# Pooling and convolution mixer, two-choice mixture of experts, layer norms

A Trainium2 kernel in raw Bass, and a series of changes to it. Each change is traced through the code, then its result is given.

The kernel turns 576 tokens into channel-major form, projects and mixes them with a pooling and a convolution branch, normalises them, and routes each token to two of 32 experts. For every 64-row expert tile the vector engine builds a one-hot matrix, the tensor engine gathers the rows and runs the expert's products, and the scalar and vector engines empty PSUM. The sync engine loads expert weights into a ring of three slots inside `blocks`, and the GPSIMD engine adds each finished tile into `sums_dram` with an accumulating indirect DMA. A closing layer norm reads the sums back into `total`, builds rows of `normed` on the vector, scalar and GPSIMD engines, and stores them. Order between engines comes from hand-written semaphores, which are also used for waits between instructions of one engine.

## The inputs

The reference program's inputs, by name, type and shape:

~~~text
x_prompt: float32 [1, 512, 1024]
x_sample: float32 [8, 8, 1024]
state_pool: float32 [8, 15, 512]
state_conv: float32 [8, 2, 512]
w_in: float32 [1024, 2048]
w_pool_map: float32 [4, 128, 128]
pool_scale: float32 [512]
conv_w: float32 [3, 512]
w_out: float32 [1024, 1024]
ln1_g: float32 [1024]
ln1_b: float32 [1024]
w_group: float32 [1024, 4]
b_group: float32 [4]
w_expert: float32 [1024, 32]
b_expert: float32 [32]
w1: float32 [32, 1024, 512]
w3: float32 [32, 1024, 512]
w2: float32 [32, 512, 1024]
ln2_g: float32 [1024]
ln2_b: float32 [1024]
~~~

## The kernel

This version passes the check below. Parts that the changes do not touch are left out, as marked.

~~~python
from contextlib import ExitStack
import concourse.bass as bass
from concourse import mybir
F32 = mybir.dt.float32
BF16 = mybir.dt.bfloat16
I32 = mybir.dt.int32
ALU = mybir.AluOpType
ACT = mybir.ActivationFunctionType
AX = mybir.AxisListType
P = 128
D = 1024
KD = D // P
SEQ = 512
NB, NS = 8, 8
T = SEQ + NB * NS
HALF = T // 2
NT = 5
ROWS = [P, P, P, P, NB * NS]
DP = 512
NG = DP // P
HIST, CHIST = 15, 2
PV = HIST + SEQ
VEXT = PV + NB * (HIST + NS)
PU = CHIST + SEQ
UEXT = PU + NB * (CHIST + NS)
VTAIL = HIST * (1 + NB)
UTAIL = CHIST * (1 + NB)
EG, EPG = 4, 8
E = EG * EPG
NR = EG + E
F = 512
KF = F // P
SLOTS = 64
XTILES = (2 * T) // SLOTS
TILES = E + XTILES
NQ = (T - 1) // SLOTS
ALPHA = 2.0 ** 0.25
EPS = 1e-5
RING = 3
BLK = KD * F
FH = F // 2
DH = D // 2
KH = KD // 2
BH, BY, BX, BXT, BHT = range(5)
def build(nc, x_prompt, x_sample, state_pool, state_conv, w_in, w_pool_map, pool_scale, conv_w, w_out,
# ... lines 46 to 48 left out
    with ctx:
        def sb(name, shape, dt=F32):
            return ctx.enter_context(nc.sbuf_tensor(name, shape, dt))
        def sem(name):
            return ctx.enter_context(nc.semaphore(name))
        sums_dram = nc.dram_tensor("expert_sums", (T + SLOTS, D), F32).ap()
        x_tok = sb("x_tok", [P, NT, D])
        blocks = sb("blocks", [P, 9, BLK])
        io = sb("io", [P, 6, D])
        equal = sb("equal", [P, 2 * NT, SLOTS])
        w_router = sb("w_router", [P, KD, NR])
        b_router = sb("b_router", [P, NR])
        ln1 = sb("ln1", [P, 2, D])
        ident = sb("ident", [P, P])
        before = sb("before", [P, P], BF16)
        ones = sb("ones", [P, P], BF16)
        iota = sb("iota", [P, SLOTS])
        rev = sb("rev", [P, EPG])
        edges = sb("edges", [P, NQ])
        tokval = sb("tokval", [P, NT])
        pad_row = sb("pad_row", [P, 1])
        chan = sb("chan", [P, NG, 4])
        w_map = sb("w_map", [P, NG, P])
        logits = sb("logits", [P, NT, NR])
        stats = sb("stats", [P, 2, 6])
        mv = sb("mv", [P, 2])
        rstd = sb("rstd", [P, NT, 2])
        std = sb("std", [P, 1])
        eps = sb("eps", [P, 2])
        gates = sb("gates", [P, NT, 2])
        rel = sb("rel", [P, 2 * NT])
        slot_row = sb("slot_row", [P, TILES], I32)
        slot_gate = sb("slot_gate", [P, TILES])
        scatter_idx = sb("scatter_idx", [P, 1], I32)
        extra = sb("extra", [1, XTILES + 1], I32)
        w1_slot = [blocks[:, b, :].rearrange("p (k f) -> p k f", k=KD) for b in (0, 3, 7)]
        w3_slot = [blocks[:, b, :].rearrange("p (k f) -> p k f", k=KD) for b in (1, 4, 8)]
        w2_slot = [blocks[:, b, :].rearrange("p (k d) -> p k d", k=KF) for b in (2, 5, 6)]
# ... lines 87 to 121 left out
            def take(*shape):
                n = 1
                for s in shape:
                    n *= s
                a = next(a for a in areas if a[0] + n <= a[1])
                a[0] += n
                v = io_flat[:, a[0] - n:a[0]]
                names = ["a", "b", "c", "d"][:len(shape)]
                if len(shape) > 1:
                    v = v.rearrange(f"p ({' '.join(names)}) -> p {' '.join(names)}",
                                    **dict(zip(names[1:], shape[1:])))
                return v
# ... lines 134 to 140 left out
        past_pos = take(NT * 2, NQ)
        g_hot, g_tmp, g_exp = take(NT, EG), take(NT, EG), take(NT, EG)
        e_val, e_tmp = take(NT, EPG), take(NT, EPG)
        e_hot = take(NT, 2, EPG)
        top = take(4, NT)
        best = take(NT)
        lift = take(NT)
        cnt, further, upto, first = take(E), take(E), take(E), take(E)
        pos, quot, base, expert, tile_no, col = [take(NT * 2) for _ in range(6)]
        hot_col = io_flat[:, 0:640].rearrange("p (a c) -> p a c", a=10)
        hot_tile = io_flat[:, 640:640 + 10 * TILES].rearrange("p (a c) -> p a c", a=10)
        slot_val = io_flat[:, 1140:1140 + 20 * TILES].rearrange("p (a b c) -> p a b c", a=10, b=2)
        over = io_flat[:, 2140:2140 + XTILES * E].rearrange("p (a e) -> p a e", a=XTILES)
        over_n = take(XTILES)
        SHARED = 2
        head = blocks[:, 0:3, :].rearrange("p a b -> p (a b)")
        total = head[:, 0:NT * D].rearrange("p (j d) -> p j d", j=NT)
        normed = head[:, NT * D:NT * 2 * D].rearrange("p (j d) -> p j d", j=NT)
        ln2 = head[:, NT * 2 * D:NT * 2 * D + 2 * D].rearrange("p (a d) -> p a d", a=2)
        ps = ctx.enter_context(nc.psum_tensor("ps", [P, 8, 512], F32))
        x_loaded = [sem(f"x_loaded{j}") for j in range(NT)]
        value_loaded = [sem(f"value_loaded{c}") for c in range(NG)]
        win_loaded = [sem(f"win_loaded{c}") for c in range(1, 4)]
        wout_loaded = [sem(f"wout_loaded{h}") for h in range(2)]
        rows_loaded = sem("rows_loaded")
        router_loaded = sem("router_loaded")
        ln1_loaded = sem("ln1_loaded")
        consts_made = sem("consts_made")
        fills_made = sem("fills_made")
        tile_padded = sem("tile_padded")
        x_turned = sem("x_turned")
        xT_act, xT_dve = sem("xT_act"), sem("xT_dve")
        rows_turned = sem("rows_turned")
        rows_kept = sem("rows_kept")
# ... lines 175 to 183 left out
        var_ready, std_ready = sem("var_ready"), sem("std_ready")
        x1_turned = sem("x1_turned")
        x1T_act, x1T_dve = sem("x1T_act"), sem("x1T_dve")
        logits_done, logits_kept = sem("logits_done"), sem("logits_kept")
        diff_ready, exp_ready = sem("diff_ready"), sem("exp_ready")
        mask_ready = sem("mask_ready")
        pos_done, count_done = sem("pos_done"), sem("count_done")
        table_rhs_ready = sem("table_rhs_ready")
        table_done, table_ready = sem("table_done"), sem("table_ready")
        extra_ready = sem("extra_ready")
        w1_loaded = [sem(f"w1_loaded{u}") for u in range(RING)]
        w3_loaded = [sem(f"w3_loaded{u}") for u in range(RING)]
        w2_loaded = [sem(f"w2_loaded{u}") for u in range(RING)]
        matched, rel_moved = sem("matched"), sem("rel_moved")
        loads_due = sem("loads_due")
        hot_ready = sem("hot_ready")
        fetched, xe_kept = sem("fetched"), sem("xe_kept")
        xe_turned, xeT_ready = sem("xe_turned"), sem("xeT_ready")
        h_done, silu_ready, h_ready = sem("h_done"), sem("silu_ready"), sem("h_ready")
        h_turned, hT_ready = sem("h_turned"), sem("hT_ready")
        y_done, ylo_kept, yhi_kept = sem("y_done"), sem("ylo_kept"), sem("yhi_kept")
        index_ready, issued = sem("index_ready"), sem("issued")
        scattered = sem("scattered")
        ln2_loaded = sem("ln2_loaded")
        total_loaded = [sem(f"total_loaded{j}") for j in range(NT)]
        bias_ready, centred = sem("bias_ready"), sem("centred")
        gained = sem("gained")
        dve_out, pool_out = sem("dve_out"), sem("pool_out")
        out_stored = sem("out_stored")
        step = sem("step")
        block = ctx.enter_context(nc.Block())
        def wait(eng, semaphore, value):
            if not (isinstance(value, int) and value == 0):
                eng.wait_ge(semaphore, value)
        turn_banks = [4, 5, 0, 1, 2, 3, 4, 5, 2, 3]
        def token_rows(tensor_prompt, tensor_sample, j):
            if j < NT - 1:
                return tensor_prompt[0, j * P:(j + 1) * P, :]
            return tensor_sample.rearrange("b s d -> (b s) d")
        @block.sync
        def _(sp):
            win = w_in.rearrange("(p k) c -> p k c", k=KD)
            wout = w_out.rearrange("(j p) d -> p j d", p=P)
            def load_x(j):
                sp.dma_start(x_tok[0:ROWS[j], j, :], token_rows(x_prompt, x_sample, j)).then_inc(x_loaded[j], 16)
            def load_values(c):
                sp.dma_start(win_a[:, :, c * P:(c + 1) * P], win[:, :, c * P:(c + 1) * P]).then_inc(value_loaded[c], 16)
            for j in range(3):
                load_x(j)
# ... lines 233 to 249 left out
            sp.dma_start(ln1[:, 1, :], ln1_b.partition_broadcast(P)).then_inc(ln1_loaded, 16)
            def load_w1(u, e):
                load_in(w1_slot[u], w1, e, w1_loaded[u])
            def load_w3(u, e):
                load_in(w3_slot[u], w3, e, w3_loaded[u])
            def load_in(slot, w, e, loaded):
                src = w[e] if isinstance(e, int) else w[bass.DynSlice(e, 1)].rearrange("e d f -> (e d) f")
                sp.dma_start(slot.rearrange("p (g c) f -> p g c f", g=2),
                             src.rearrange("(g p c) f -> p g c f", g=2, c=KH)).then_inc(loaded, 16)
            def load_w2(u, e):
                sp.dma_start(w2_slot[u], expert_w2(e)).then_inc(w2_loaded[u], 16)
            def expert_w2(e):
                src = w2[e] if isinstance(e, int) else w2[bass.DynSlice(e, 1)].rearrange("e f d -> (e f) d")
                return src.rearrange("(k p) d -> p k d", p=P)
            load_w1(0, 0)
            load_w3(0, 0)
            load_w2(0, 0)
            sp.wait_ge(in_done, 4)
            sp.dma_start(win_a, win[:, :, 3 * DP:4 * DP]).then_inc(win_loaded[1], 16)
            load_w1(1, 1)
            load_w3(1, 1)
            sp.wait_ge(in_done, 8)
            sp.dma_start(win_b, win[:, :, DP:2 * DP]).then_inc(win_loaded[2], 16)
            sp.wait_ge(in_done, 12)
            sp.dma_start(win_a, wout[:, :, 0:512]).then_inc(wout_loaded[0], 16)
            sp.wait_ge(in_done, 16)
            sp.dma_start(win_b, wout[:, :, 512:D]).then_inc(wout_loaded[1], 16)
            sp.wait_ge(in_dve, 8)
            sp.wait_ge(utail_kept, NG)
            sp.wait_ge(tail_stored, 64)
            load_w2(1, 1)
            load_w2(2, 2)
            sp.wait_ge(out_done, 2 * NT - 1)
            load_w1(2, 2)
            load_w3(2, 2)
            def load_tile(u, n, seq):
                b = (u - 1) % RING
                before, own = (n + 1) * 16 if u else n * 16, (n + 1) * 16
                sp.wait_ge(h_done, seq - 2)
                sp.sem_inc(loads_due, 1)
                sp.wait_ge(w3_loaded[b], before)
                sp.sem_inc(loads_due, 1)
                load_w1(u, seq)
                sp.wait_ge(w2_loaded[b], before)
                sp.sem_inc(loads_due, 1)
                load_w3(u, seq)
                sp.wait_ge(y_done, seq - 2)
                sp.sem_inc(loads_due, 1)
                sp.wait_ge(w1_loaded[u], own)
                sp.sem_inc(loads_due, 1)
                load_w2(u, seq)
            with sp.Fori(1, E // RING) as n:
                for u in range(RING):
                    load_tile(u, n, n * RING + u)
            for e in range(E // RING * RING, E):
                load_tile(e % RING, e // RING, e)
            sp.wait_ge(extra_ready, 1)
            n_extra = sp.value_load(extra[0:1, XTILES:XTILES + 1], min_val=0, max_val=XTILES)
            with sp.If(n_extra > 0):
                sp.wait_ge(y_done, E - 2)
                e = sp.value_load(extra[0:1, 0:1], min_val=0, max_val=E - 1)
                load_w1(2, e)
                load_w3(2, e)
                load_w2(2, e)
            with sp.If(n_extra > 1):
                with sp.Fori(1, n_extra) as v:
                    sp.wait_ge(y_done, v + E)
                    e = sp.value_load(extra[0:1, bass.DynSlice(v, 1)], min_val=0, max_val=E - 1)
                    load_w1(2, e)
                    load_w3(2, e)
                    load_w2(2, e)
            sp.wait_ge(y_done, E - 1)
            sp.dma_start(ln2[:, 0, :], ln2_g.partition_broadcast(P)).then_inc(ln2_loaded, 16)
            sp.dma_start(ln2[:, 1, :], ln2_b.partition_broadcast(P)).then_inc(ln2_loaded, 16)
            sp.wait_ge(scattered, n_extra * 16 + 16 * E)
            for j in range(NT):
                r = ROWS[j]
                sp.dma_start(total[0:r, j], sums_dram[j * P:j * P + r]).then_inc(total_loaded[j], 16)
            for j in (0, 2, 1, 3, 4):
                if j < SHARED:
                    sp.wait_ge(pool_out, j + 1)
                else:
                    sp.wait_ge(dve_out, j - SHARED + 1)
                sp.dma_start(token_rows(y_prompt, y_sample, j), normed[0:ROWS[j], j, :]).then_inc(out_stored, 16)
            sp.wait_ge(out_stored, 16 * NT)
        @block.tensor
        def _(pe):
            x_view = x_tok[:, :, :].rearrange("p j (q k) -> p j k q", k=KD)
            pe.wait_ge(consts_made, 1)
            def turn_x(j):
                r = ROWS[j]
                pe.wait_ge(x_loaded[j], 16)
                for h in range(2):
                    if j >= 3:
                        pe.wait_ge(xT_dve if h else xT_act, (1, 3)[j - 3])
                    b = turn_banks[(2 * j + h) ]
                    for i in range(4):
                        mm = pe.transpose(ps[:, b, i * r:(i + 1) * r], x_view[0:r, j, 4 * h + i, :], ident[0:r, 0:r])
                    mm.then_inc(x_turned, 1)
            for j in range(3):
                turn_x(j)
            def turn_rows():
                pe.wait_ge(rows_loaded, 80)
                for g in range(NG):
                    mm = pe.transpose(ps[:, 6, g * 120:(g + 1) * 120], pool_rows[0:120, g * P:(g + 1) * P],
                                      ident[0:120, 0:120])
                mm.then_inc(rows_turned, 1)
                for g in range(NG):
                    pe.transpose(ps[:, 7, g * 4:(g + 1) * 4], chan_rows[0:4, g * P:(g + 1) * P], ident[0:4, 0:4])
                    mm = pe.transpose(ps[:, 7, 16 + g * 16:32 + g * 16], conv_rows[0:16, g * P:(g + 1) * P],
                                      ident[0:16, 0:16])
                mm.then_inc(rows_turned, 1)
            def project(c):
                part, g = c // NG, c % NG
                if part == 0:
                    pe.wait_ge(value_loaded[g], 16)
                elif g == 0:
                    pe.wait_ge(win_loaded[part - 1], 16)
                if c in (2, 3) or 4 <= c < 10:
                    pe.wait_ge(in_act, c - 1)
                elif c >= 10:
                    pe.wait_ge(in_dve, c - 9)
                w = (win_a, win_b)[part % 2]
                for h in range(2):
                    if c == 0 and h:
                        turn_x(3)
                        turn_x(4)
                    if c == 0:
                        pe.wait_ge(xT_act, (3, NT)[h])
                        pe.wait_ge(xT_dve, (3, NT)[h])
                    for k in range(KD):
                        mm = pe.matmul(ps[:, 2 * (c % 2) + h, 0:HALF], w[:, k, g * P:(g + 1) * P],
                                       xT[:, k, h * HALF:(h + 1) * HALF], start=(k == 0), stop=(k == KD - 1))
                mm.then_inc(in_done, 1)
            def pool_map(g):
                pe.wait_ge(pooled_ready, g + 1)
                if g:
                    pe.wait_ge(map_kept, g)
                else:
                    pe.wait_ge(rows_kept, 2)
                for h in range(2):
# ... lines 391 to 393 left out
            def turn_tail(tail, n):
                for g in range(NG):
                    pe.transpose(ps[0:n, 4, g * P:(g + 1) * P], tail[:, g, 0:n], ident[:, :])
                    mm = pe.transpose(ps[0:NB * n, 5, g * P:(g + 1) * P], tail[:, g, n:n + NB * n], ident[:, :])
                mm.then_inc(tail_turned, 1)
# ... lines 399 to 428 left out
            def out_project_samples():
                j, o = NT - 1, 2 * (NT - 1)
                pe.wait_ge(out_kept, o - 3)
                for k in range(KD):
                    for h in range(2):
                        mm = pe.matmul(ps[64 * h:64 * h + 64, o % 4, :], mixT[:, k, SEQ:T], (win_a, win_b)[h][:, k, :],
                                       start=(k == 0), stop=(k == KD - 1))
                mm.then_inc(out_done, 1)
            def turn_x1(j):
                r = ROWS[j]
                pe.wait_ge(x1_ready, j + 1)
                if j:
                    pe.wait_ge(x1T_act, j)
                    pe.wait_ge(x1T_dve, j)
                else:
                    pe.wait_ge(tail_kept, 2)
                for k in range(KD):
# ... lines 446 to 478 left out
            for i in range(NT):
                for j in range(i + 1):
                    mm = pe.matmul(ps[:, 5, i * E:(i + 1) * E], before[:, :] if j == i else ones[:, :], mask[:, j, :],
                                   start=(j == 0), stop=(j == i))
            mm.then_inc(pos_done, 1)
# ... lines 484 to 486 left out
            def fetch(seq, i):
                pe.wait_ge(hot_ready, seq + 1)
                for j in range(NT):
                    for g in range(2):
                        mm = pe.matmul(ps[64 * g:64 * g + 64, BX, :], hot[i][:, j, :], x_tok[:, j, g * DH:(g + 1) * DH],
                                       start=(j == 0), stop=(j == NT - 1))
                mm.then_inc(fetched, 1)
            def turn_tile(seq):
                pe.wait_ge(xe_kept, seq + 1)
                v = xe.rearrange("p (q c) -> p c q", c=KH)
                for c in range(KH):
                    mm = pe.transpose(ps[:, BXT, c * P:(c + 1) * P], v[:, c, :], ident[:, :])
                mm.then_inc(xe_turned, 1)
            def hidden(u, n, seq):
                pe.wait_ge(w1_loaded[u], n * 16 + 16)
                pe.wait_ge(w3_loaded[u], n * 16 + 16)
                pe.wait_ge(xeT_ready, seq + 1)
                for k in range(KD):
# ... lines 505 to 509 left out
            def turn_hidden(seq):
                pe.wait_ge(h_ready, seq + 1)
                for c in range(2):
                    mm = pe.transpose(ps[:, BHT, c * P:(c + 1) * P], h_rows[:, c * P:(c + 1) * P], ident[:, :])
                mm.then_inc(h_turned, 1)
            def down(u, n, seq):
                pe.wait_ge(w2_loaded[u], n * 16 + 16)
                wait(pe, ylo_kept, seq)
                wait(pe, yhi_kept, seq)
                pe.wait_ge(hT_ready, seq + 1)
                for k in range(KF):
# ... lines 521 to 552 left out
                    tile(u, n, n * RING + u, (u + 1) % RING)
            tile(0, E // RING, E - 2, 1)
            tile(1, E // RING, E - 1, None)
            pe.wait_ge(extra_ready, 1)
            n_extra = pe.value_load(extra[0:1, XTILES:XTILES + 1], min_val=0, max_val=XTILES)
            with pe.If(n_extra > 0):
                with pe.Fori(0, n_extra) as v:
                    fetch(v + E, 2)
                    turn_tile(v + E)
                    tile(2, v + E // RING, v + E, None)
        @block.scalar
        def _(act):
            def copy(out, in_, **kw):
                return nc.scalar.activation(out, in_, ACT.Copy, **kw)
            for j in range(NT):
                r = ROWS[j]
                act.wait_ge(x_turned, 2 * j + 1)
                copy(xT[:, 0:4, j * P:j * P + r],
                     ps[:, turn_banks[(2 * j) ], 0:4 * r].rearrange("p (k t) -> p k t", k=4)).then_inc(xT_act, 1)
            def keep_values(g):
                act.wait_ge(in_done, g + 1)
                if g >= 2:
                    act.wait_ge(pooled_ready, g - 1)
                    act.wait_ge(vtail_kept, g - 1)
                b = 2 * (g % 2)
                v = vext[g % 2]
                copy(v[:, HIST:HIST + HALF], ps[:, b, 0:HALF])
                copy(v[:, HIST + HALF:PV], ps[:, b + 1, 0:SEQ - HALF])
                copy(v[:, PV:VEXT].rearrange("p (b t) -> p b t", b=NB)[:, :, HIST:],
                     ps[:, b + 1, SEQ - HALF:HALF].rearrange("p (b t) -> p b t", b=NB)).then_inc(in_act, 1)
            def keep_map(g):
                act.wait_ge(map_done, g + 1)
                nc.scalar.activation(mixT[:, g, 0:HALF], ps[:, 6, 0:HALF], ACT.Identity, scale=chan[:, g, 3:4])
                nc.scalar.activation(mixT[:, g, HALF:T], ps[:, 7, 0:HALF], ACT.Identity,
                                     scale=chan[:, g, 3:4]).then_inc(map_kept, 1)
            def keep_c(g):
                act.wait_ge(in_done, NG + g + 1)
                b = 2 * (g % 2)
                copy(mixT[:, NG + g, 0:HALF], ps[:, b, 0:HALF])
                copy(mixT[:, NG + g, HALF:T], ps[:, b + 1, 0:HALF]).then_inc(in_act, 1)
# ... lines 593 to 617 left out
            def keep_x1T(j):
                r = ROWS[j]
                act.wait_ge(x1_turned, 2 * j + 1)
                if j:
                    act.wait_ge(logits_done, j)
                copy(x1T[:, 0:4, 0:r], ps[:, 4, 0:4 * r].rearrange("p (k t) -> p k t", k=4)).then_inc(x1T_act, 1)
            def deviation(n, r, eps_):
                act.wait_ge(var_ready, n + 1)
                nc.scalar.activation(std[0:r, :], mv[0:r, 1:2], ACT.Sqrt, bias=eps_[0:r, :]).then_inc(std_ready, 1)
# ... lines 627 to 640 left out
            def silu_of(seq):
                act.wait_ge(h_done, seq + 1)
                nc.scalar.activation(silu, ps[:, BH, 0:FH], ACT.Silu).then_inc(silu_ready, 1)
            def keep_xe(seq):
                act.wait_ge(fetched, seq + 1)
                copy(xe, ps[:, BX, :]).then_inc(xe_kept, 1)
            def keep_xeT(seq):
                act.wait_ge(xe_turned, seq + 1)
                copy(xeT, ps[:, BXT, :].rearrange("p (c s) -> p c s", c=KH)).then_inc(xeT_ready, 1)
            def keep_y(u, seq, left):
                wait(act, scattered, left * 16)
                act.wait_ge(y_done, seq + 1)
                copy(ye[u][0:SLOTS, 0:DH], ps[0:SLOTS, BY, :]).then_inc(ylo_kept, 1)
            def tile(u, seq, left):
                silu_of(seq)
                keep_xe(seq + 1)
                keep_xeT(seq + 1)
                keep_y(u, seq, left)
# ... lines 659 to 665 left out
            tile(0, E - 2, E - 4)
            silu_of(E - 1)
            keep_y(1, E - 1, E - 3)
            act.wait_ge(extra_ready, 1)
            n_extra = act.value_load(extra[0:1, XTILES:XTILES + 1], min_val=0, max_val=XTILES)
            with act.If(n_extra > 0):
                with act.Fori(0, n_extra) as v:
                    keep_xe(v + E)
                    keep_xeT(v + E)
                    silu_of(v + E)
                    keep_y(2, v + E, v + E)
            for j in range(NT):
                r = ROWS[j]
                deviation(NT + j, r, eps[:, 1:2])
                if j < SHARED:
                    act.wait_ge(bias_ready, j + 1)
                    nc.scalar.activation(normed[0:r, j, :], total[0:r, j, :], ACT.Identity, bias=rstd[0:r, j, 1:2],
                                         scale=rstd[0:r, j, 0:1]).then_inc(centred, 1)
        @block.gpsimd
        def _(pool):
            g = nc.gpsimd
            g.memset(ident[:, :], 0.0).then_inc(fills_made, 1)
            g.memset(before[:, :], 1.0).then_inc(fills_made, 1)
            pool.wait_ge(fills_made, 2)
            g.affine_select(out=ident[:, :], in_=ident[:, :], compare_op=ALU.not_equal, fill=1.0, base=0,
                            pattern=[[-1, P]], channel_multiplier=1).then_inc(consts_made, 1)
            g.affine_select(out=before[:, :], in_=before[:, :], compare_op=ALU.is_gt, fill=0.0, base=0,
                            pattern=[[1, P]], channel_multiplier=-1)
            for i in range(2):
                g.memset(vext[i][:, 0:HIST], 0.0)
# ... lines 696 to 705 left out
            g.iota(tokval[:, :], [[P, NT]], base=1, channel_multiplier=1,
                   allow_small_or_imprecise_dtypes=True).then_inc(fills_made, 1)
            pool.wait_ge(fills_made, 4)
            g.memset(tokval[64:P, NT - 1:NT], 0.0).then_inc(consts_made, 1)
            pool.wait_ge(consts_made, 2)
            for c in range(NG):
                v = vext[c % 2]
                pool.wait_ge(in_act, c + 1)
                g.tensor_copy(vtail[:, c, 0:HIST], v[:, PV - HIST:PV])
                pool.wait_ge(pooled_ready, c + 1)
                g.tensor_copy(vtail[:, c, HIST:VTAIL].rearrange("p (b t) -> p b t", b=NB),
                              v[:, PV:VEXT].rearrange("p (b t) -> p b t", b=NB)[:, :, NS:]).then_inc(vtail_kept, 1)
            for c in range(NG):
                pool.wait_ge(in_dve, c + 1)
                v = vext[c % 2]
                g.tensor_copy(utail[:, c, 0:CHIST], v[:, PU - CHIST:PU])
                g.tensor_copy(utail[:, c, CHIST:UTAIL].rearrange("p (b t) -> p b t", b=NB),
                              v[:, PU:UEXT].rearrange("p (b t) -> p b t", b=NB)[:, :, NS:]).then_inc(utail_kept, 1)
            def add_outputs(u, seq):
                wait(pool, scattered, seq * 16)
                g.tensor_copy(scatter_idx[0:SLOTS, :],
                              slot_row[0:SLOTS, bass.DynSlice(seq, 1)]).then_inc(index_ready, 1)
                pool.wait_ge(index_ready, seq + 1)
                pool.wait_ge(ylo_kept, seq + 1)
                pool.wait_ge(yhi_kept, seq + 1)
                pool.sem_inc(issued, 1)
                g.indirect_dma_start(out=sums_dram[:, :],
                                     out_offset=bass.IndirectOffsetOnAxis(ap=scatter_idx[0:SLOTS, 0:1], axis=0),
                                     in_=ye[u][0:SLOTS, :], in_offset=None, bounds_check=last_row,
                                     oob_is_err=True, compute_op=ALU.add).then_inc(scattered, 16)
            last_row = pool.to_reg(T + SLOTS - 1)
            pool.wait_ge(table_ready, 1)
            pool.wait_ge(x1_stored, 16 * NT)
            for seq in range(RING):
                add_outputs(seq, seq)
            with pool.Fori(1, E // RING) as n:
                for u in range(RING):
                    add_outputs(u, n * RING + u)
            add_outputs(0, E - 2)
            add_outputs(1, E - 1)
            pool.wait_ge(extra_ready, 1)
            n_extra = pool.value_load(extra[0:1, XTILES:XTILES + 1], min_val=0, max_val=XTILES)
            with pool.If(n_extra > 0):
                with pool.Fori(0, n_extra) as v:
                    add_outputs(2, v + E)
            pool.wait_ge(ln2_loaded, 32)
            for j in range(SHARED):
                row = normed[0:ROWS[j], j, :]
                pool.wait_ge(centred, j + 1)
                g.tensor_tensor(row, row, ln2[0:ROWS[j], 0, :], ALU.mult).then_inc(gained, 1)
                pool.wait_ge(gained, j + 1)
                g.tensor_tensor(row, row, ln2[0:ROWS[j], 1, :], ALU.add).then_inc(pool_out, 1)
        @block.vector
        def _(dve):
            v = nc.vector
            steps = [0]
            deviations = [0]
            def settled(ins):
                steps[0] += 1
                ins.then_inc(step, 1)
                dve.wait_ge(step, steps[0])
            v.memset(x_tok[ROWS[NT - 1]:P, NT - 1, :], 0.0).then_inc(tile_padded, 1)
            for j in range(NT):
                r = ROWS[j]
                dve.wait_ge(x_turned, 2 * j + 2)
                v.tensor_copy(xT[:, 4:8, j * P:j * P + r],
                              ps[:, turn_banks[(2 * j + 1) ], 0:4 * r].rearrange("p (k t) -> p k t", k=4)
                              ).then_inc(xT_dve, 1)
            dve.wait_ge(rows_turned, 1)
            v.tensor_copy(poolT, ps[:, 6, 0:480].rearrange("p (j t) -> p j t", j=NG)).then_inc(rows_kept, 1)
            dve.wait_ge(rows_turned, 2)
            v.tensor_copy(chan[:, :, :], ps[:, 7, 0:16].rearrange("p (j t) -> p j t", j=NG))
            v.tensor_copy(convT, ps[:, 7, 16:80].rearrange("p (j t) -> p j t", j=NG)).then_inc(rows_kept, 1)
            dve.wait_ge(rows_kept, 2)
            dve.wait_ge(fills_made, 3)
            settled(v.reciprocal(counts, counts))
            for c in range(NG):
                w = 2 << c
                val = vext[c % 2]
                sample = val[:, PV:VEXT].rearrange("p (b t) -> p b t", b=NB)
                if c >= 2:
# ... lines 787 to 805 left out
            for c in range(NG):
# ... lines 807 to 810 left out
                if c < 2:
                    dve.wait_ge(vtail_kept, NG)
                else:
                    dve.wait_ge(utail_kept, c - 1)
                v.tensor_copy(us[:, :, 0:CHIST], convT[:, c, :].rearrange("p (b t) -> p b t", b=NB))
# ... lines 816 to 819 left out
                settled(v.tensor_tensor(us[:, :, CHIST:], gate[:, SEQ:T].rearrange("p (b t) -> p b t", b=NB),
                                        ps[:, b + 1, SEQ - HALF:HALF].rearrange("p (b t) -> p b t", b=NB), ALU.mult))
                dve.sem_inc(in_dve, 1)
                gp, gs = gate[:, 0:SEQ], gate[:, SEQ:T].rearrange("p (b t) -> p b t", b=NB)
                v.tensor_scalar(gp, u[:, 0:SEQ], chan[:, c, 0:1], None, ALU.mult)
# ... lines 825 to 834 left out
            def residual(h, j):
                o = h * (NT - 1) + j
                dve.wait_ge(out_done, o + 1)
                if o == 0:
                    dve.wait_ge(xT_act, NT)
                x = x_tok[:, j, h * 512:(h + 1) * 512]
                return v.scalar_tensor_tensor(x, x, ALPHA, ps[:, o % 4, :], ALU.mult, ALU.add)
            def residual_samples():
                j, o = NT - 1, 2 * (NT - 1)
                dve.wait_ge(out_done, o + 1)
                for h in range(2):
                    x = x_tok[0:64, j, h * 512:(h + 1) * 512]
                    last = v.scalar_tensor_tensor(x, x, ALPHA, ps[64 * h:64 * h + 64, o % 4, :], ALU.mult, ALU.add)
                return last
            def deviation_of(row, r):
                v.bn_stats(stats[0:r, 0, :], row[:, 0:512])
                settled(v.bn_stats(stats[0:r, 1, :], row[:, 512:D]))
                settled(v.bn_aggr(mv[0:r, :], stats[0:r, :, :].rearrange("p a b -> p (a b)")))
                dve.sem_inc(var_ready, 1)
            def scale_of(r, scale):
                deviations[0] += 1
                dve.wait_ge(std_ready, deviations[0])
                settled(v.reciprocal(scale, std[0:r, :]))
            def norm1(j):
                r = ROWS[j]
                settled(residual_samples() if j == NT - 1 else residual(1, j))
                dve.sem_inc(out_kept, 1)
                row = x_tok[0:r, j, :]
                deviation_of(row, r)
# ... lines 864 to 867 left out
            def keep_x1T(j):
                r = ROWS[j]
                dve.wait_ge(x1_turned, 2 * j + 2)
                if j:
                    dve.wait_ge(logits_done, j)
                v.tensor_copy(x1T[:, 4:8, 0:r], ps[:, 5, 0:4 * r].rearrange("p (k t) -> p k t", k=4)).then_inc(x1T_dve, 1)
            def keep_logits(j):
                r = ROWS[j]
                dve.wait_ge(logits_done, j + 1)
                v.tensor_tensor(logits[0:r, j, :], ps[0:r, 6 + j % 2, 0:NR], b_router[0:r, :], ALU.add).then_inc(logits_kept, 1)
# ... lines 878 to 895 left out
            def choose(n_, src, largest, hot, tmp):
                wide = [P, NT, n_]
                settled(v.tensor_reduce(largest, src, AX.X, ALU.max))
                settled(v.tensor_tensor(tmp, src, largest.unsqueeze(2).to_broadcast(wide), ALU.is_equal))
                settled(v.tensor_tensor(tmp, tmp, rev[:, 0:n_].unsqueeze(1).to_broadcast(wide), ALU.mult))
                settled(v.tensor_reduce(best, tmp, AX.X, ALU.max))
                settled(v.tensor_tensor(hot, tmp, best.unsqueeze(2).to_broadcast(wide), ALU.is_equal))
# ... lines 903 to 923 left out
            A = 2 * NT
            def row(x, n):
                return x.unsqueeze(1).to_broadcast([P, n, x.shape[-1]])
            settled(v.tensor_tensor(prod, pick, row(iota[:, 0:E], A), ALU.mult))
            settled(v.tensor_reduce(expert, prod, AX.X, ALU.add))
            dve.wait_ge(tail_stored, 64)
            dve.wait_ge(pos_done, 1)
            settled(v.tensor_tensor(product, picked, ps[:, 5, 0:NT * E].rearrange("p (n e) -> p n e", n=NT)
                                    .unsqueeze(2).to_broadcast([P, NT, 2, E]), ALU.mult))
            settled(v.tensor_reduce(pos, prod, AX.X, ALU.add))
            settled(v.tensor_scalar(col, pos, float(SLOTS), 1.0e6, ALU.is_ge, ALU.mult))
            settled(v.scalar_tensor_tensor(base, expert, float(SLOTS), pos, ALU.mult, ALU.add))
            settled(v.tensor_tensor(rel[:, :], base, col, ALU.add))
            def match_slots(seq, used):
                wait(dve, fetched, used)
                wait(dve, hot_ready, seq)
                wait(dve, rel_moved, seq)
                v.tensor_tensor(equal[:, :, :], iota[:, :].unsqueeze(1).to_broadcast([P, A, SLOTS]),
                                rel[:, :].unsqueeze(2).to_broadcast([P, A, SLOTS]), ALU.is_equal).then_inc(matched, 1)
            def sum_choices(seq, i):
                dve.wait_ge(matched, seq + 1)
                both = equal[:, :, :].rearrange("p (n k) c -> p n k c", k=2)
                v.tensor_tensor(hot[i], both[:, :, 0, :], both[:, :, 1, :], ALU.add).then_inc(hot_ready, 1)
            def move_rel(seq):
                dve.wait_ge(matched, seq + 1)
                v.tensor_scalar(rel[:, :], rel[:, :], -float(SLOTS), None, ALU.add).then_inc(rel_moved, 1)
            def make_hot(seq, i, used):
                match_slots(seq, used)
                move_rel(seq)
                sum_choices(seq, i)
            make_hot(0, 0, 0)
            match_slots(1, 0)
            sum_choices(1, 1)
            dve.wait_ge(exp_ready, 2)
            settled(v.tensor_reduce(best, g_exp, AX.X, ALU.add))
            settled(v.tensor_scalar(lift, ex, 1.0, ALPHA, ALU.add, ALU.mult))
            settled(v.tensor_tensor(lift, lift, best, ALU.mult))
            settled(v.reciprocal(gates[:, :, 0], lift))
            settled(v.tensor_tensor(gates[:, :, 1], gates[:, :, 0], ex, ALU.mult))
            settled(v.memset(gates[64:P, NT - 1, :], 0.0))
            dve.wait_ge(count_done, 1)
            settled(v.tensor_copy(cnt, ps[:, 6, 0:E]))
            settled(v.tensor_tensor(past_cnt, cnt.unsqueeze(2).to_broadcast([P, E, NQ]), row(edges[:, :], E), ALU.is_gt))
# ... lines 967 to 1002 left out
            settled(v.scalar_tensor_tensor(slot_row[0:SLOTS, :], token, -1.0, empty, ALU.add, ALU.add))
            dve.sem_inc(table_ready, 1)
            def products(seq):
                dve.wait_ge(silu_ready, seq + 1)
                v.scalar_tensor_tensor(h_rows, silu, slot_gate[:, bass.DynSlice(seq, 1)], ps[:, BH, FH:2 * FH],
                                       ALU.mult, ALU.mult).then_inc(h_ready, 1)
            def keep_hT(seq):
                dve.wait_ge(h_turned, seq + 1)
                v.tensor_copy(hT, ps[:, BHT, 0:2 * P].rearrange("p (c s) -> p c s", c=2)).then_inc(hT_ready, 1)
            def keep_y(u, seq, left):
                wait(dve, scattered, left * 16)
                dve.wait_ge(y_done, seq + 1)
                v.tensor_copy(ye[u][0:SLOTS, DH:D], ps[64:64 + SLOTS, BY, :]).then_inc(yhi_kept, 1)
            def tile(u, seq, left, hot_too=True):
                products(seq)
                if hot_too:
                    make_hot(seq + 2, (u + 2) % RING, seq)
                keep_hT(seq)
                keep_y(u, seq, left)
# ... lines 1022 to 1024 left out
                for u in range(RING):
                    tile(u, n * RING + u, n * RING + (u - 2))
            tile(0, E - 2, E - 4, False)
            tile(1, E - 1, E - 3, False)
            n_extra = dve.value_load(extra[0:1, XTILES:XTILES + 1], min_val=0, max_val=XTILES)
            with dve.If(n_extra > 0):
                with dve.Fori(0, n_extra) as i:
                    make_hot(i + E, 2, i + E)
                    tile(2, i + E, i + E, False)
            for j in range(NT):
                r, row_j = ROWS[j], total[0:ROWS[j], j, :]
                scale, bias = rstd[0:r, j, 0:1], rstd[0:r, j, 1:2]
                dve.wait_ge(total_loaded[j], 16)
                deviation_of(row_j, r)
                if j < SHARED:
                    scale_of(r, scale)
                    v.scalar_tensor_tensor(bias, mv[0:r, 0:1], -1.0, scale, ALU.mult, ALU.mult).then_inc(bias_ready, 1)
                else:
                    if j == SHARED:
                        dve.wait_ge(ln2_loaded, 32)
                    v.scalar_tensor_tensor(row_j, row_j, mv[0:r, 0:1], ln2[0:r, 0, :], ALU.subtract, ALU.mult)
                    scale_of(r, scale)
                    v.scalar_tensor_tensor(normed[0:r, j, :], row_j, scale, ln2[0:r, 1, :], ALU.mult,
                                           ALU.add).then_inc(dve_out, 1)
_INS = ["x_prompt", "x_sample", "state_pool", "state_conv", "w_in", "w_pool_map", "pool_scale", "conv_w", "w_out",
        "ln1_g", "ln1_b", "w_group", "b_group", "w_expert", "b_expert", "w1", "w3", "w2", "ln2_g", "ln2_b"]
_OUTS = [(1, SEQ, D), (NB, NS, D), (1, HIST, DP), (1, CHIST, DP), (NB, HIST, DP), (NB, CHIST, DP)]
def kernel(**inputs):
    import numpy as np
    import concourse.bacc as bacc
    from concourse.bass_utils import run_bass_kernel_spmd
    nc = bacc.Bacc("TRN2", target_bir_lowering=False, num_devices=1)
    arrays, args = {}, []
    for name in _INS:
        a = np.ascontiguousarray(inputs[name])
        arrays[f"in_{name}"] = a
        args.append(nc.dram_tensor(f"in_{name}", a.shape, mybir.dt.from_np(a.dtype), kind="ExternalInput").ap())
    for i, shape in enumerate(_OUTS):
        args.append(nc.dram_tensor(f"out_{i}", shape, F32, kind="ExternalOutput").ap())
# ... lines 1064 to 1067 left out
~~~

## The check

Each version is built for the chip and then run in the instruction-level simulator with its race detector on. The run must end, and the outputs must be finite and agree with the reference within bounds. A version can fail by a data race (a PSUM bank conflict among them), a semaphore race, a deadlock, NaN or inf, wrong values, a read of memory that it has not written, or a refusal by the build. The simulator fills memory that was never written with NaN and refuses most reads of bytes that still belong to an earlier tile.

## Change 1, to the kernel above

~~~diff
--- before.py
+++ after.py
@@ -195,7 +195,6 @@
         w3_loaded = [sem(f"w3_loaded{u}") for u in range(RING)]
         w2_loaded = [sem(f"w2_loaded{u}") for u in range(RING)]
         matched, rel_moved = sem("matched"), sem("rel_moved")
-        loads_due = sem("loads_due")
         hot_ready = sem("hot_ready")
         fetched, xe_kept = sem("fetched"), sem("xe_kept")
         xe_turned, xeT_ready = sem("xe_turned"), sem("xeT_ready")
@@ -282,27 +281,17 @@
             sp.wait_ge(out_done, 2 * NT - 1)
             load_w1(2, 2)
             load_w3(2, 2)
-            def load_tile(u, n, seq):
-                b = (u - 1) % RING
-                before, own = (n + 1) * 16 if u else n * 16, (n + 1) * 16
+            def load_tile(u, seq, e):
                 sp.wait_ge(h_done, seq - 2)
-                sp.sem_inc(loads_due, 1)
-                sp.wait_ge(w3_loaded[b], before)
-                sp.sem_inc(loads_due, 1)
-                load_w1(u, seq)
-                sp.wait_ge(w2_loaded[b], before)
-                sp.sem_inc(loads_due, 1)
-                load_w3(u, seq)
+                load_w1(u, e)
+                load_w3(u, e)
                 sp.wait_ge(y_done, seq - 2)
-                sp.sem_inc(loads_due, 1)
-                sp.wait_ge(w1_loaded[u], own)
-                sp.sem_inc(loads_due, 1)
-                load_w2(u, seq)
+                load_w2(u, e)
             with sp.Fori(1, E // RING) as n:
                 for u in range(RING):
-                    load_tile(u, n, n * RING + u)
+                    load_tile(u, n * RING + u, n * RING + u)
             for e in range(E // RING * RING, E):
-                load_tile(e % RING, e // RING, e)
+                load_tile(e % RING, e, e)
             sp.wait_ge(extra_ready, 1)
             n_extra = sp.value_load(extra[0:1, XTILES:XTILES + 1], min_val=0, max_val=XTILES)
             with sp.If(n_extra > 0):
~~~

The change removes `loads_due` and the `w1_loaded`, `w2_loaded` and `w3_loaded` waits from `load_tile`, leaving only its waits on `h_done` and `y_done`. Two things are to be checked: whether `h_done` at `seq - 2` means that `w1_slot[u]` and `w3_slot[u]` are loaded, read and free, and whether `y_done` at `seq - 2` means the same for `w2_slot[u]`.

`load_tile` refills slot `u = seq % 3`, last used by tile `seq - 3`. `silu_of` waits for `h_done` at `seq + 1` before it reads tile `seq`, so `seq - 2` is the count of tile `seq - 3`. That tile's `hidden` opens with waits for the full 16 of its load on `w1_loaded[u]` and on `w3_loaded[u]`. Matmuls complete in program order, as the Trainium skill's TensorE page states, so both slots were loaded, read and are free. No two expert-weight loads in flight share a semaphore.

Both `keep_y` functions take `y_done` at `seq + 1` as tile `seq`, and `down` opens with `pe.wait_ge(w2_loaded[u], n * 16 + 16)`. At `seq - 2` the old `w2_slot[u]` has therefore landed and been consumed.

The deleted waits watched the neighbouring slot `b` or the tile's own `w1` load, which fill other blocks, and no printed line waits on `loads_due`. The loop still covers tiles 3 to 29 and the tail 30 and 31, with `e` equal to `seq`, so every refill stays ordered.

Verdict: it passes the check.

Result: the version passed the check.

## Change 2, on top of change 1

~~~diff
--- before.py
+++ after.py
@@ -314,11 +314,11 @@
             for j in range(NT):
                 r = ROWS[j]
                 sp.dma_start(total[0:r, j], sums_dram[j * P:j * P + r]).then_inc(total_loaded[j], 16)
-            for j in (0, 2, 1, 3, 4):
-                if j < SHARED:
-                    sp.wait_ge(pool_out, j + 1)
+            for j in range(NT):
+                if j % 2:
+                    sp.wait_ge(pool_out, j // 2 + 1)
                 else:
-                    sp.wait_ge(dve_out, j - SHARED + 1)
+                    sp.wait_ge(dve_out, j // 2 + 1)
                 sp.dma_start(token_rows(y_prompt, y_sample, j), normed[0:ROWS[j], j, :]).then_inc(out_stored, 16)
             sp.wait_ge(out_stored, 16 * NT)
         @block.tensor
@@ -666,8 +666,8 @@
             for j in range(NT):
                 r = ROWS[j]
                 deviation(NT + j, r, eps[:, 1:2])
-                if j < SHARED:
-                    act.wait_ge(bias_ready, j + 1)
+                if j % 2:
+                    act.wait_ge(bias_ready, j // 2 + 1)
                     nc.scalar.activation(normed[0:r, j, :], total[0:r, j, :], ACT.Identity, bias=rstd[0:r, j, 1:2],
                                          scale=rstd[0:r, j, 0:1]).then_inc(centred, 1)
         @block.gpsimd
@@ -738,11 +738,11 @@
                 with pool.Fori(0, n_extra) as v:
                     add_outputs(2, v + E)
             pool.wait_ge(ln2_loaded, 32)
-            for j in range(SHARED):
+            for i, j in enumerate(range(1, NT, 2)):
                 row = normed[0:ROWS[j], j, :]
-                pool.wait_ge(centred, j + 1)
+                pool.wait_ge(centred, i + 1)
                 g.tensor_tensor(row, row, ln2[0:ROWS[j], 0, :], ALU.mult).then_inc(gained, 1)
-                pool.wait_ge(gained, j + 1)
+                pool.wait_ge(gained, i + 1)
                 g.tensor_tensor(row, row, ln2[0:ROWS[j], 1, :], ALU.add).then_inc(pool_out, 1)
         @block.vector
         def _(dve):
@@ -1025,11 +1025,11 @@
                 scale, bias = rstd[0:r, j, 0:1], rstd[0:r, j, 1:2]
                 dve.wait_ge(total_loaded[j], 16)
                 deviation_of(row_j, r)
-                if j < SHARED:
+                if j % 2:
                     scale_of(r, scale)
                     v.scalar_tensor_tensor(bias, mv[0:r, 0:1], -1.0, scale, ALU.mult, ALU.mult).then_inc(bias_ready, 1)
                 else:
-                    if j == SHARED:
+                    if j == 0:
                         dve.wait_ge(ln2_loaded, 32)
                     v.scalar_tensor_tensor(row_j, row_j, mv[0:r, 0:1], ln2[0:r, 0, :], ALU.subtract, ALU.mult)
                     scale_of(r, scale)
~~~

The change gives the odd rows of the closing normalisation to the scalar and GPSIMD engines and the even rows to the vector engine. Two things are to be checked: whether each store waits for the `pool_out` or `dve_out` count that its row of `normed` brings, and whether `mv`, `std` and `rstd` are still read before reuse when the two kinds of row alternate.

The GPSIMD loop finishes row 1, then row 3, raising `pool_out` to 1 and 2; the stores of those rows await `j // 2 + 1`, which is 1 and 2. The vector engine raises `dve_out` to 1, 2 and 3 for rows 0, 2 and 4, and their stores await the same values. Upstream, `bias_ready` and `centred` rise at rows 1 and 3 and are awaited at 1 and 2. Both readers of `ln2` wait for 32 first. Every store names its own row's count.

`mv` is rewritten by `bn_aggr`. Before that, `scale_of` has waited for `std_ready`, so the scalar engine's Sqrt has read `mv`. The vector engine's own last reader of `mv` is followed by at least the next row's two `bn_stats` and a `step` wait. `std` is rewritten only after the next `var_ready`, which follows `settled(v.reciprocal(scale, std[0:r, :]))`. `rstd` has separate columns for each `j`. In an even row the settled reciprocal also stands between the in-place write of `row_j` and its read, so alternating rows share nothing unordered.

Verdict: it passes the check.

Result: the version passed the check.

## Change 3, on top of change 2

~~~diff
--- before.py
+++ after.py
@@ -152,7 +152,6 @@
         slot_val = io_flat[:, 1140:1140 + 20 * TILES].rearrange("p (a b c) -> p a b c", a=10, b=2)
         over = io_flat[:, 2140:2140 + XTILES * E].rearrange("p (a e) -> p a e", a=XTILES)
         over_n = take(XTILES)
-        SHARED = 2
         head = blocks[:, 0:3, :].rearrange("p a b -> p (a b)")
         total = head[:, 0:NT * D].rearrange("p (j d) -> p j d", j=NT)
         normed = head[:, NT * D:NT * 2 * D].rearrange("p (j d) -> p j d", j=NT)
@@ -925,7 +924,6 @@
             settled(v.tensor_tensor(rel[:, :], base, col, ALU.add))
             def match_slots(seq, used):
                 wait(dve, fetched, used)
-                wait(dve, hot_ready, seq)
                 wait(dve, rel_moved, seq)
                 v.tensor_tensor(equal[:, :, :], iota[:, :].unsqueeze(1).to_broadcast([P, A, SLOTS]),
                                 rel[:, :].unsqueeze(2).to_broadcast([P, A, SLOTS]), ALU.is_equal).then_inc(matched, 1)
@@ -933,12 +931,11 @@
                 dve.wait_ge(matched, seq + 1)
                 both = equal[:, :, :].rearrange("p (n k) c -> p n k c", k=2)
                 v.tensor_tensor(hot[i], both[:, :, 0, :], both[:, :, 1, :], ALU.add).then_inc(hot_ready, 1)
-            def move_rel(seq):
-                dve.wait_ge(matched, seq + 1)
+            def move_rel():
                 v.tensor_scalar(rel[:, :], rel[:, :], -float(SLOTS), None, ALU.add).then_inc(rel_moved, 1)
             def make_hot(seq, i, used):
                 match_slots(seq, used)
-                move_rel(seq)
+                move_rel()
                 sum_choices(seq, i)
             make_hot(0, 0, 0)
             match_slots(1, 0)
~~~

The change removes `SHARED`, the `hot_ready` wait in `match_slots`, and the `matched` wait and argument of `move_rel`. Two things are to be checked: whether `equal` and `rel` are overwritten only after `sum_choices` and `match_slots` have read them, and whether every call of `move_rel` fits its new signature, so that `rel_moved` reaches each count that `match_slots` awaits.

All three helpers run on the vector engine. `match_slots` reads `rel` over 640 elements per partition and writes `equal`, `move_rel` rewrites `rel` in place, and `sum_choices` reads `equal`. In `make_hot(0, 0, 0)` the waits of `match_slots` have the value 0, so `wait` emits nothing. The comparison is issued, and the `v.tensor_scalar` on `rel` follows at once, since `dve.wait_ge(matched, seq + 1)` is gone from `move_rel`. The Trainium skill's VectorE page says that the drain after an operation is not a data-visibility fence. Nothing orders the write of `rel` after the comparison's read of it.

`equal` has a second fault: `match_slots(1, 0)` awaits only `rel_moved` at 1, raised by an instruction issued before `sum_choices(0, 0)`. It stands later in the stream, so `rel` is met first.

As for the signature, the one printed call, `move_rel()` in `make_hot`, fits it, and it raises the 1 that `match_slots(1, 0)` awaits. That first count is reached, but `rel` may be overwritten while its reader is unfinished, which is a data race.

Verdict: it fails with a data race.

Result: the version failed with a data race.

~~~text
RaceCondition: Single-core race (core 0)
WRITE(rel) without proper synchronization with prior op READ(rel) which is DVE instruction #170, but this WRITE is only synchronized with DVE instructions through #169.
Prior Instruction I-2139 : DVE TensorTensor wait:S[step]>=82 out=[dt.float32@equal_set:[[640, 128], [1, 640]]] in=[dt.float32@iota_set:[[64, 128], [0, 10], [1, 64]], dt.float32@rel_set:[[10, 128], [1, 10], [0, 64]]] op=AluOpType.is_equal  update:S[matched]++1
Current Instruction I-2140 : DVE TensorScalarPtr out=[dt.float32@rel_set:[[10, 128], [1, 10]]] in=[dt.float32@rel_set:[[10, 128], [1, 10]], -64] op0=AluOpType.add reverse0=False op1=AluOpType.bypass reverse1=False apply_transpose=False is_tensor_scalar_addr=False is_scalar_tensor_tensor=False is_tensor_tensor_scan=False negate_second_output=False  update:S[rel_moved]++1
~~~

## Change 4, on top of change 1

~~~diff
--- before.py
+++ after.py
@@ -195,6 +195,7 @@
         w3_loaded = [sem(f"w3_loaded{u}") for u in range(RING)]
         w2_loaded = [sem(f"w2_loaded{u}") for u in range(RING)]
         matched, rel_moved = sem("matched"), sem("rel_moved")
+        loads_due = sem("loads_due")
         hot_ready = sem("hot_ready")
         fetched, xe_kept = sem("fetched"), sem("xe_kept")
         xe_turned, xeT_ready = sem("xe_turned"), sem("xeT_ready")
@@ -738,11 +739,11 @@
                 with pool.Fori(0, n_extra) as v:
                     add_outputs(2, v + E)
             pool.wait_ge(ln2_loaded, 32)
-            for j in range(SHARED):
+            for i, j in enumerate(range(1, NT, 2)):
                 row = normed[0:ROWS[j], j, :]
-                pool.wait_ge(centred, j + 1)
+                pool.wait_ge(centred, i + 1)
                 g.tensor_tensor(row, row, ln2[0:ROWS[j], 0, :], ALU.mult).then_inc(gained, 1)
-                pool.wait_ge(gained, j + 1)
+                pool.wait_ge(gained, i + 1)
                 g.tensor_tensor(row, row, ln2[0:ROWS[j], 1, :], ALU.add).then_inc(pool_out, 1)
         @block.vector
         def _(dve):
~~~

The change declares `loads_due` again and makes the GPSIMD engine's closing loop work on rows 1 and 3 of `normed`. Two things are to be checked: whether `centred` at `i + 1` means that row `j` of `normed` has been written for this loop, and whether `pool_out` at `j + 1` means that the row the sync engine stores is finished.

The scalar engine still runs under `if j < SHARED:`, so it writes rows 0 and 1 of `normed` and raises `centred` to 1 after row 0 and to 2 after row 1. The GPSIMD loop now pairs `i = 0` with `j = 1`. It waits for `centred` at 1 and then multiplies row 1 in place. That count speaks only for row 0. For row 1 the scalar engine still has `deviation(NT + j, r, eps[:, 1:2])`, a wait for `bias_ready` at 2, and its own write of the row. Neither engine waits for the other's write of row 1, so two writes to row 1 are unordered, and the multiply can take old contents of `blocks`.

`pool_out` at 1 now means row 1's addition, while the sync engine takes it as row 0. Row 0 would be stored without gain and shift, and the second trip works on row 3, which the vector engine owns. Those faults come later: the unordered pair on row 1 sits in the loop's first multiply. The outcome is a data race on `normed`.

Verdict: it fails with a data race.

Result: the version failed with a data race.

~~~text
RaceCondition: Single-core race (core 0)
WRITE(blocks) without proper synchronization with prior op WRITE(blocks) which is Pool instruction #105, but this WRITE is only synchronized with Pool instructions through #103.
Prior Instruction I-1796 :  PL TensorTensor wait:S[centred]>=1 out=[dt.float32@blocks_set+6144:[[36864, 128], [1, 1024]]] in=[dt.float32@blocks_set+6144:[[36864, 128], [1, 1024]], dt.float32@blocks_set+10240:[[36864, 128], [1, 1024]]] op=AluOpType.mult  update:S[gained]++1
Current Instruction I-1605 : ACT Activation wait:S[bias_ready]>=2 out=[dt.float32@blocks_set+6144:[[36864, 128], [1, 1024]]] in=[dt.float32@blocks_set+1024:[[36864, 128], [1, 1024]], dt.float32@rstd_set+3:[[10, 128], [1, 1]], dt.float32@rstd_set+2:[[10, 128], [1, 1]], 0] func=ActivationFunctionType.Identity  update:S[centred]++1
~~~
